# A change to a kernel

A Trainium2 kernel in raw Bass. Each change is traced through the code before it is run; then its result is given, and at the end why.

## The inputs

From the reference program:

~~~python
D_MODEL = 1024
BATCH = 1
SEQ = 256
DEPTH = 2
DEC_BATCH = 1
DEC_SEQ = 64
PAST_LEN = 512
CHUNK = 64
N_EVEN = (DEPTH + 1) // 2
N_ODD = DEPTH // 2
EPS = 1e-6
A_HEADS = 8
A_HEAD_DIM = 64
A_W = A_HEADS * A_HEAD_DIM
IDX_HEADS = 4
IDX_DIM = 64
TOPK_MAX = 256
Q_BLOCK = 64
N_BUCKETS = 32
MAX_DISTANCE = 128
B_HEADS = 4
B_KEY_DIM = 64
B_VAL_DIM = 128
B_KW = B_HEADS * B_KEY_DIM
B_VW = B_HEADS * B_VAL_DIM
B_GATE_RANK = 16
B_GATE_TAU = 16.0
C_HEADS = 8
C_HEAD_DIM = 128
C_W = C_HEADS * C_HEAD_DIM
CONV_WIDTH = 4
CONV_CH = 3 * C_W
D_FF = 2816
EVEN_SIZES = (A_W, A_W, A_W, IDX_HEADS * IDX_DIM, IDX_DIM, IDX_HEADS, B_KW, B_KW, B_VW, B_VW, B_GATE_RANK)
EVEN_IN = 3 * A_W + IDX_HEADS * IDX_DIM + IDX_DIM + IDX_HEADS + 2 * B_KW + 2 * B_VW + B_GATE_RANK
ODD_SIZES = (CONV_CH, C_W, C_HEADS, C_HEADS)
ODD_IN = CONV_CH + C_W + 2 * C_HEADS
kernel_name = 'streaming_dsa_gla_gdn_macaron_step'
~~~

The reference program's inputs, by name, type and shape:

~~~text
x_prompt: float32 [1, 256, 1024]
x_sample: float32 [1, 64, 1024]
cache_attn_k: float32 [1, 1, 512, 8, 64]
cache_attn_v: float32 [1, 1, 512, 8, 64]
cache_idx_k: float32 [1, 1, 512, 64]
state_gla: float32 [1, 1, 4, 64, 128]
state_delta: float32 [1, 1, 8, 128, 128]
state_conv: float32 [1, 1, 3, 3072]
ffn_norm: float32 [2, 2, 1024]
ffn_w_gate: float32 [2, 2, 1024, 2816]
ffn_w_up: float32 [2, 2, 1024, 2816]
ffn_w_down: float32 [2, 2, 2816, 1024]
mix_norm: float32 [2, 1024]
ev_w_in: float32 [1, 1024, 3412]
ev_q_norm: float32 [1, 64]
ev_k_norm: float32 [1, 64]
rel_bias: float32 [32, 8]
ev_gate_w2: float32 [1, 16, 256]
ev_gate_b2: float32 [1, 256]
ev_gla_norm: float32 [1, 128]
ev_w_out: float32 [1, 1024, 1024]
od_w_in: float32 [1, 1024, 4112]
od_conv_w: float32 [1, 4, 3072]
od_a_log: float32 [1, 8]
od_dt_bias: float32 [1, 8]
od_norm: float32 [1, 128]
od_w_out: float32 [1, 1024, 1024]
~~~

## The kernel

This version passes the check below. Parts that the changes do not touch are left out, as marked.

~~~python
from contextlib import ExitStack
import concourse.bass as bass
from concourse import mybir
ALU = mybir.AluOpType
ACT = mybir.ActivationFunctionType
F32 = mybir.dt.float32
F32R = mybir.dt.float32r
AX = mybir.AxisListType.X
P = 128
D = 1024
KT = D // P
TP, TS = 256, 64
T = TP + TS
# ... lines 14 to 16 left out
NCH = T // CH
# ... lines 18 to 20 left out
EPS = 1e-6
# ... lines 22 to 25 left out
A_H, A_D, A_PAIRS = 8, 64, 4
# ... lines 27 to 31 left out
C_H, C_D, C_PAIRS = 8, 128, 4
N_BUCKETS, MAX_DIST = 32, 128
# ... lines 34 to 45 left out
T_QI, T_KI, T_AB, T_Q, T_K, T_QB, T_KB, T_VB, T_V, T_RB = 0, 2, 3, 4, 8, 12, 14, 16, 20, 24
N_EV = 2 * len(EV_LOADS)
OD_TILES = list(range(8, 16)) + list(range(0, 8)) + list(range(16, 32))
N_OD = len(OD_TILES)
GU_FFN = [0, 22 + 14, 22 + 14 + 22, 22 + 14 + 22 + 22 + 16]
GU_EV = 22
# ... lines 52 to 57 stand in the diff
def bucket_runs():
    def bucket(rel):
        n, half = abs(rel), N_BUCKETS // 2
        exact = half // 2
        if n >= exact:
            j = max(j for j in range(half - exact + 1) if n ** exact >= exact ** exact * (MAX_DIST // exact) ** j)
            n = min(half - 1, exact + j)
        return n + (half if rel > 0 else 0)
# ... lines 66 to 73 left out
def build(nc, I, O):
    with ExitStack() as ctx:
# ... lines 76 to 79 left out
        PS = ctx.enter_context(nc.psum_tensor("PS", [P, 8 * 512], F32))
# ... lines 81 to 93 left out
        xT, _ = place("xT", KT, T)
# ... lines 95 to 102 left out
        rs, _ = place("rs", 1280)
# ... lines 104 to 110 left out
        def bank(b, n=512, at=0):
            return PS[:, b * 512 + at:b * 512 + at + n]
        def banks(b, m, n):
            return PS[:, b * 512:(b + m) * 512].rearrange("p (a c) -> p a c", a=m)[:, :, 0:n]
        def view(t, at, *dims):
            n = 1
            for d in dims:
                n *= d
            flat = t[:, at:at + n]
            if len(dims) == 1:
                return flat
            names = "abcd"[:len(dims)]
            return flat.rearrange(f"p ({' '.join(names)}) -> p {' '.join(names)}",
                                  **{n_: d for n_, d in zip(names, dims)})
        act = view(RA, 0, FT, T)
        squares = view(RA, 0, KT, T)
# ... lines 127 to 142 left out
        square = view(RB, n, T); n += T
# ... lines 144 to 193 left out
        Dm = view(RB, n, NCH, C_PAIRS, P); n += 2560
# ... lines 195 to 200 left out
        colG = view(RB, n, 2, NCH, C_PAIRS); n += 40
        egc = view(RB, n, NCH, C_PAIRS); n += 20
        ncol = view(RB, n, NCH, C_PAIRS); n += 20
        bhalf = view(RB, n, NCH, C_PAIRS); n += 20
        klc = view(RB, n, NCH, C_PAIRS); n += 20
# ... lines 206 to 209 left out
        cv = view(RB, n, 3, C_PAIRS, NCH, P); n += 24 * T
# ... lines 211 to 213 left out
        uT = view(RB, n, NCH, C_PAIRS, P); n += 2560
        At = view(RB, n, NCH, C_PAIRS, P); n += 2560
        Kl = view(RB, n, NCH, C_PAIRS, P); n += 2560
        lm_at = n
        Lm = view(RB, n, NCH, C_PAIRS, P); n += 2560
        Vb = Lm
        assert n <= high_at, n
        tT = view(RA, 0, NCH, C_PAIRS, P)
        yT = view(RA, 2560, NCH, C_PAIRS, P)
        vnew = view(RA, 5120, C_PAIRS, 2, P)
        Rr = view(RA, 6144, C_PAIRS, P)
# ... lines 225 to 236 left out
        tanh_g = view(rs, 0, 2, T)
        gated = view(rs, 640, 2, T)
# ... lines 239 to 263 left out
        sq_done, total_ready, norm_sum, norm_recip, norm_rstd, h_ready = (sem(s) for s in (
            "sq_done", "total_ready", "norm_sum", "norm_recip", "norm_rstd", "h_ready"))
        consts = sem("consts")
        params_in, x_in, caches_in, small_in, out_sem = (sem(s) for s in (
            "params_in", "x_in", "caches_in", "small_in", "out_sem"))
        pool_step, dve_step, act_step = sem("pool_step"), sem("dve_step"), sem("act_step")
# ... lines 270 to 314 left out
                if DN_FFN[f] <= n < DN_FFN[f] + KT:
                    return lo_done, halves_before(f, FT + n - DN_FFN[f] + 1)
            return dn_done, n + 1
        X_FFN = [0, 16, 24, 40]
        X_EV, X_OD = 8, 32
# ... lines 320 to 326 stand in the diff
        s = {k: sem("ev_" + k) for k in names.split()}
        names = ("evac ab_in ab_pe conv th silu zero_v masks g1 g2 g_rows col_pe cols_ready row_pe "
                 "row_used dexp sq sum recip rstd kq_ready kk_pe kk_used kt_evac vt_pe "
                 "vt_evac t1 u1_pe u1_evac bm y_pe y_evac t_pe u_pe t_upd u_upd cs_pe cs_evac eg qe ks_pe r_ready "
                 "vn_pe vn_evac o_pe s_pe s_upd osq osum orecip orstd osp zt og states ds_in gexp spread")
# ... lines 332 to 334 left out
        def _(sp):
            def load_gu(n):
                if n >= 2:
                    sp.wait_ge(*gu_free(n - 2))
                for dst, src in gu_source(n):
                    sp.dma_start(dst, src).then_inc(gu_loaded[n % 2], 16)
            def load_dn(n):
                if n >= 2:
                    sp.wait_ge(*dn_free(n - 2))
                dst, src = dn_source(n)
                sp.dma_start(dst, src).then_inc(dn_loaded[n % 2], 16)
            def ffn(f, following):
                wg, wu = ffn_w(I["ffn_w_gate"], f), ffn_w(I["ffn_w_up"], f)
                with sp.Fori(1, FT // 2) as i:
                    for slot in range(2):
                        sp.wait_ge(lo_done, halves_before(f, slot - 1) + 4 * i)
                        for j, w in enumerate((wg, wu)):
                            dst = gu[:, slot, j * 1024:(j + 1) * 1024].rearrange("p (k c) -> p k c", k=KT)
                            sp.dma_start(dst, w[:, :, bass.ds(256 * i + P * slot, P)]).then_inc(gu_loaded[slot], 16)
# ... lines 354 to 359 left out
                with sp.Fori(1, KT // 2) as i:
                    for slot in range(2):
                        sp.wait_ge(lo_done, halves_before(f, FT + slot - 1) + 4 * i)
                        sp.dma_start(dn[:, slot, :].rearrange("p (k c) -> p k c", k=FT),
                                     wd[:, :, bass.ds(256 * i + P * slot, P)]).then_inc(dn_loaded[slot], 16)
# ... lines 365 to 370 stand in the diff
            sp.dma_start(ipn, I["cache_idx_k"][0, 0].rearrange("(t p) d -> p t d", p=P)).then_inc(caches_in, 16)
            sp.dma_start(Sg5,
                         I["state_gla"][0, 0].rearrange("(a b) d e -> a (b d) e", b=2).rearrange("a q e -> q a e")).then_inc(caches_in, 16)
            sp.dma_start(w2[0:B_RANK, :], I["ev_gate_w2"][0]).then_inc(caches_in, 16)
            ffn(0, GU_EV)
# ... lines 376 to 379 left out
            sp.wait_ge(gu_done, GU_EV + len(EV_LOADS))
# ... lines 381 to 385 left out
            sp.wait_ge(x_upd, X_FFN[1] + 2)
            sp.wait_ge(out_sem, 16 * 8)
            sp.dma_start(Sd[:, 1, :, :], I["state_delta"][0, 0].rearrange("h d e -> d h e")).then_inc(o["ds_in"], 16)
            ffn(2, GU_OD)
            sp.wait_ge(x_upd, X_OD + 2)
            for at, c0, width in ((0, 4 * D, 16), (16, 4 * D, 16), (32, 4 * D + C_H, C_H)):
                sp.dma_start(wab[:, :, at:at + width],
# ... lines 393 to 397 left out
            sp.wait_ge(gu_done, GU_OD + 16)
# ... lines 399 to 404 left out
        def _(pe):
            mm, tr = pe.matmul, pe.transpose
            def prologue():
                pe.wait_ge(consts, 1)
                pe.wait_ge(x_in, 32)
                for i in range(3):
                    rows = P if i < 2 else TS
                    for half in range(2):
                        for k in range(4):
                            ins = tr(bank(2 * i + half)[:, k * P:k * P + rows],
                                     xnat[0:rows, i, (4 * half + k) * P:(4 * half + k + 1) * P], ident[0:rows, 0:rows])
                        ins.then_inc(pro_pe, 1)
                pe.wait_ge(params_in, 16 * 11)
                tr(bank(6)[:, 0:54], rs[0:54, 0:P], ident[0:54, 0:54])
                tr(bank(6)[:, 54:150], rs[0:96, P:2 * P], ident[0:96, 0:96])
                tr(bank(6)[:, 150:222], rs[0:72, 2 * P:3 * P], ident[0:72, 0:72]).then_inc(pro_pe, 1)
            def norm(r):
                if r == 0:
                    pe.wait_ge(pro_evac, 7)
                    for k in range(KT):
                        if k % 2 == 0:
                            pe.wait_ge(sq_done, k // 2 + 1)
                        ins = mm(bank(6, T), ones[:, :], squares[:, k, :], start=(k == 0), stop=(k == KT - 1))
# ... lines 428 to 495 left out
            def even():
# ... lines 497 to 507 left out
                for l in range(len(EV_LOADS)):
# ... lines 509 to 513 left out
                    if l == 5:
                        combine_x()
                    if l == 6:
                        raw_scores_y()
                    if l == 7:
                        combine_y()
# ... lines 520 to 527 stand in the diff
                attention()
                pe.wait_ge(s["ob_ready"], 4)
                pe.wait_ge(s["pv_evac"], 5)
                project_out(DN_EV, X_EV)
            def key_token_rows():
                pe.wait_ge(s["ev_evac"], T_KI + 1)
# ... lines 534 to 549 left out
            def combine_x():
                pe.wait_ge(s["raw_used"], 1)
                pe.wait_ge(s["dwi_ready"], 1)
# ... lines 553 to 561 left out
            def combine_y():
                pe.wait_ge(s["raw_used"], 2)
                pe.wait_ge(s["comb_used"], 1)
                weigh(4, bank(7)[CH:P, :], lambda p: rYS[:, p, 0:512])
                weigh(4, bank(4)[CH:P, 0:64], lambda p: rYS[:, p, 512:NK_S])
                weigh(1, bank(4)[0:CH, 128:256], lambda p: rY1[:, p, :], s["comb"])
            def head_sums(squared, free, n_free, done):
                pe.wait_ge(free, n_free)
                for p in range(4):
                    pe.wait_ge(squared, p + 1)
# ... lines 572 to 578 stand in the diff
            def token_rows():
                pe.wait_ge(s["ev_evac"], N_EV)
                pe.wait_ge(s["k_ready"], 4)
                pe.wait_ge(s["gate_used"], 1)
                for name, first, src, done in (("v", 0, T_V, s["vtr"]), ("k", 4, T_K, s["ktr"])):
                    for i in range(3):
# ... lines 585 to 589 left out
            def gla():
                pe.wait_ge(s["q_ready"], 8)
# ... lines 592 to 686 left out
                values(3)
                scores(4)
                turn(4)
                values(4)
            def odd():
                for l in range(16):
# ... lines 693 to 712 stand in the diff
                value_rows((4,))
                recurrence()
                pe.wait_ge(o["og"], NCH)
                project_out(DN_OD, X_OD)
            def gates():
                pe.wait_ge(o["ab_in"], 48)
# ... lines 719 to 730 left out
            def gate_rows(half):
                if half == 0:
                    pe.wait_ge(o["cols_ready"], 1)
                else:
                    pe.wait_ge(o["row_used"], 1)
                    pe.wait_ge(o["eg"], 1)
                for h in range(4):
                    ins = mm(bank(4 + h, T), ident[0:C_H, 4 * half + h:4 * half + h + 1].to_broadcast([C_H, P]),
                             growv(2)[0:C_H, :], start=True, stop=True)
                ins.then_inc(o["row_pe"], 1)
# ... lines 741 to 747 stand in the diff
                             start=True, stop=True)
                ins.then_inc(o["sum"], 1)
            def key_rstd(g):
                pe.wait_ge(o["rstd"], g + 1)
                if g:
                    pe.wait_ge(o["kq_ready"], g)
                for u in range(10):
                    ins = mm(PS[:, 2048 + u * P:2048 + (u + 1) * P], hcol[:, g, u:u + 1].to_broadcast([P, P]),
                             ident[:, :], start=True, stop=True)
                ins.then_inc(o["spread"], 1)
# ... lines 758 to 761 left out
            def key_products():
                pe.wait_ge(o["kq_ready"], 4)
                for c in range(NCH):
# ... lines 765 to 767 left out
                    for p in range(C_PAIRS):
# ... lines 769 to 772 left out
            def first_inverse():
                for c in range(NCH):
                    pe.wait_ge(o["t1"], c + 1)
                    if c == 0:
                        pe.wait_ge(o["kt_evac"], NCH)
                    else:
                        pe.wait_ge(o["u1_evac"], c)
                    for p in range(C_PAIRS):
                        ins = tr(bank(7)[:, p * P:(p + 1) * P], tT[:, c, p, :], ident[:, :])
                    ins.then_inc(o["u1_pe"], 1)
            def double_inverse(level):
                def y(c):
# ... lines 785 to 790 left out
                    for p in range(C_PAIRS):
                        ins = mm(bank(4 + m % 2)[:, p * P:(p + 1) * P], Dm[:, c, p, :], uT[:, c, p, :], start=True, stop=True)
                    ins.then_inc(o["y_pe"], 1)
                def tu(c):
# ... lines 795 to 798 left out
                    if level < 4:
                        if m:
                            pe.wait_ge(o["t_upd"], m)
                        for p in range(C_PAIRS):
# ... lines 803 to 806 left out
                    for p in range(C_PAIRS):
                        ins = mm(bank(7)[:, p * P:(p + 1) * P], tT[:, c, p, :], yT[:, c, p, :], start=True, stop=True)
                    ins.then_inc(o["u_pe"], 1)
                if level == 0:
                    pe.wait_ge(o["u1_evac"], NCH)
# ... lines 812 to 817 left out
            def value_rows(chunks):
                for c in chunks:
# ... lines 820 to 824 left out
                    for p in range(C_PAIRS):
                        ins = tr(bank(c % 4)[:, p * P:(p + 1) * P], cv[:, 2, p, c, :], ident[:, :])
                    ins.then_inc(o["vt_pe"], 1)
            def out_sums(n_):
                pe.wait_ge(o["osq"], n_ + 1)
                for p in range(C_PAIRS):
# ... lines 831 to 833 left out
            def out_rstd(n_):
# ... lines 835 to 837 left out
                for p in range(C_PAIRS):
# ... lines 839 to 841 left out
            def recurrence():
                pe.wait_ge(o["u_upd"], 5 * NCH)
                pe.wait_ge(o["vt_evac"], NCH)
                pe.wait_ge(o["qe"], C_PAIRS)
# ... lines 846 to 848 left out
                for n_, c in enumerate(CHUNK_ORDER):
# ... lines 850 to 854 left out
                    for p in range(C_PAIRS):
# ... lines 856 to 863 left out
                    for p in range(C_PAIRS):
                        ins = mm(bank(1)[:, p * P:(p + 1) * P], uT[:, c, p, :], Rr[:, p, :], start=True, stop=True)
# ... lines 866 to 869 left out
                    for p in range(C_PAIRS):
# ... lines 871 to 877 left out
                    for p in range(C_PAIRS):
# ... lines 879 to 895 left out
            def epilogue():
                pe.wait_ge(x_upd, X_FFN[3] + 2 + KT)
                for i in range(3):
                    rows = P if i < 2 else TS
                    for half in range(2):
                        for k in range(4):
                            ins = tr(bank(2 * i + half)[0:rows, k * P:(k + 1) * P],
                                     xT[:, 4 * half + k, i * P:i * P + rows], ident[:, :])
# ... lines 904 to 914 left out
        def _(sc):
            act_ = sc.activation
            steps = [0]
            def link(ins):
                steps[0] += 1
                ins.then_inc(act_step, 1)
                sc.wait_ge(act_step, steps[0])
            def copy(out, in_, scale=1.0):
                return act_(out, in_, ACT.Copy, scale=scale)
            def prologue():
# ... lines 925 to 930 left out
                for r0, r1, at, src in rows:
                    sc.dma_start(rs[r0:r1, at:at + P], src).then_inc(params_in, 16)
                for row, name in ((C_QN, "ev_q_norm"), (C_KN, "ev_k_norm")):
                    for par in range(2):
                        sc.dma_start(rs[row:row + 1, par * A_D:(par + 1) * A_D], I[name]).then_inc(params_in, 16)
# ... lines 936 to 939 left out
                for i in range(3):
                    n_ = P if i < 2 else TS
                    for half in range(2):
                        sc.wait_ge(pro_pe, 2 * i + half + 1)
                        copy(xT[:, 4 * half:4 * half + 4, i * P:i * P + n_],
                             bank(2 * i + half).rearrange("p (k c) -> p k c", k=4)[:, :, 0:n_]).then_inc(pro_evac, 1)
                sc.wait_ge(pro_pe, 7)
                copy(cols[:, 0:222], bank(6, 222)).then_inc(pro_evac, 1)
            def root(r):
                sc.wait_ge(norm_recip, r + 1)
                act_(rstd, rstd, ACT.Sqrt).then_inc(norm_rstd, 1)
            def split_gate_up(f, slot, c, i):
# ... lines 952 to 965 left out
                for j in range(2):
                    copy(w_parts[:, slot, 0, j * 1024:(j + 1) * 1024], gu[:, slot, j * 1024:(j + 1) * 1024])\
                        .then_inc(hi_done, 1)
            def split_down(f, slot, m, i):
# ... lines 970 to 975 left out
                for j in range(2):
                    w = slice(j * FT * P // 2, (j + 1) * FT * P // 2)
                    copy(w_parts[:, slot, 0, w], dn[:, slot, w]).then_inc(hi_done, 1)
            def split_mix(n, t):
# ... lines 980 to 984 left out
                for half in range(2):
                    if t >= 2 and half == 0:
# ... lines 987 to 989 left out
                    copy(w_mix[:, j, 0, half * 512:(half + 1) * 512].rearrange("p (k c) -> p k c", k=4),
                         raw[:, 4 * half:4 * half + 4, :]).then_inc(mix_hi, 1)
            def h_high(r, h32):
                for k in range(KT):
                    sc.wait_ge(h_made, KT * (r // 3) + k + 1)
                    copy(h_hi[:, k, :], h32[:, k, :]).then_inc(h_hi_done, 1)
            def ffn(f, gain, x_base):
                def tanh(slot, c, i):
                    sc.wait_ge(scaled, FT * f + 1 + c + 2 * i)
# ... lines 999 to 1009 stand in the diff
                with sc.Fori(0, FT // 2 - 1) as i:
                    split_gate_up(f, 0, 2, i)
                    tanh(1, 1, i)
                    split_gate_up(f, 1, 3, i)
                    tanh(0, 2, i)
# ... lines 1015 to 1022 left out
            def even():
                split_mix(GU_EV, 0)
                split_mix(GU_EV, 1)
                for p in range(A_PAIRS):
                    sc.wait_ge(s["kct_pe"], p + 1)
                    copy(kcT[:, p, :], bank(p)).then_inc(s["kct_evac"], 1)
                sc.wait_ge(s["kct_pe"], 5)
                copy(kiT[0:IDX_D, TP:TP + PAST], bank(7)[0:IDX_D, :])
                copy(kiT[IDX_D:P, TP:TP + PAST], bank(7)[0:IDX_D, :]).then_inc(s["kct_evac"], 1)
                root(NORM_EV)
                h_high(NORM_EV, h32_even)
                for l, tiles in enumerate(EV_LOADS):
                    for j, done in ((0, gu_half), (1, gu_done)):
# ... lines 1036 to 1039 left out
                        if T_VB <= t < T_VB + 4:
                            dst = vbx[:, (t - T_VB) // 2, :, (t % 2) * CH:(t % 2 + 1) * CH]
                            copy(dst, bank(t % 4, T).rearrange("p (c t) -> p c t", t=CH)).then_inc(s["ev_evac"], 1)
                        else:
                            copy(pr[0:w, t, :], bank(t % 4, T)[0:w, :]).then_inc(s["ev_evac"], 1)
# ... lines 1045 to 1049 left out
                    if l == 5:
                        for p in range(4):
                            sc.wait_ge(s["ev_evac"], T_Q + p + 1)
                            act_(sqE[:, p, :], pr[:, T_Q + p, :], ACT.Square).then_inc(s["qsq"], 1)
# ... lines 1054 to 1059 left out
                    if l == 9:
                        sc.wait_ge(s["qsum"], 1)
                        for p in range(4):
                            act_(sqE[:, p, :], pr[:, T_K + p, :], ACT.Square).then_inc(s["ksq"], 1)
                        sc.wait_ge(s["qk_recip"], 1)
                        act_(rs[:, 0:4 * T], rs[:, 0:4 * T], ACT.Sqrt).then_inc(s["qk_rstd"], 1)
                    if l == 11:
                        sc.wait_ge(s["qk_recip"], 2)
                        act_(rs[:, 0:4 * T], rs[:, 0:4 * T], ACT.Sqrt).then_inc(s["qk_rstd"], 1)
                sc.wait_ge(s["g_neg"], 1)
                link(act_(gx2, gx2, ACT.Exp))
                act_(gx2, gx2, ACT.Ln, bias=1.0).then_inc(s["g_ln"], 1)
                for name, dst, first in (("v", vtok, 0), ("k", ktok, 4)):
                    for i in range(3):
                        n_ = P if i < 2 else TS
                        sc.wait_ge(s[name + "tr"], i + 1)
                        copy(dst[0:n_, i, :], bank(first + i)[0:n_, :]).then_inc(s[name + "tok_evac"], 1)
# ... lines 1077 to 1084 left out
                copy(vp, PS[:, 0:1280].rearrange("p (u e) -> p u e", e=P)).then_inc(s["vp_evac"], 1)
                sc.wait_ge(s["kl_pe"], 1)
                copy(kl_bd, PS[:, 1536:2816].rearrange("p (a c e) -> p a c e", a=2, e=P)).then_inc(s["kl_evac"], 1)
                sc.wait_ge(s["go_pe"], 1)
                for p in range(B_PAIRS):
                    copy(oT[:, 4 + 2 * p:6 + 2 * p, :].rearrange("p a (c t) -> p c a t", t=CH),
# ... lines 1091 to 1093 left out
                act_(sqE, oT[:, 4:8, :], ACT.Square).then_inc(s["gsq"], 1)
# ... lines 1095 to 1097 left out
                act_(rs[:, 0:4 * T], rs[:, 0:4 * T], ACT.Sqrt).then_inc(s["grstd"], 1)
# ... lines 1099 to 1104 left out
                def turned(b):
# ... lines 1106 to 1109 left out
                    for kt, bk in enumerate([[4], [5], [4, 5], [4, 5], [5, 6, 7, 0, 1]][b]):
                        w = min(P, nk - kt * P)
                        ins = copy(pT[0:w, pt_slot(b) + kt, :], bank(bk)[0:w, :])
# ... lines 1113 to 1124 left out
            def odd():
                def tile_out(t):
# ... lines 1127 to 1130 left out
                    if t < 24:
                        if t >= 4:
                            sc.wait_ge(o["conv"], t - 3)
                        copy(qp[:, t % 4, 3:259], bank(t % 4, TP))
                        copy(qp[:, t % 4, 262:326], bank(t % 4)[:, TP:T]).then_inc(o["evac"], 1)
                    else:
                        copy(zT[:, t - 24, :], bank(t % 4, T)).then_inc(o["evac"], 1)
# ... lines 1138 to 1142 left out
                def square(g):
                    sc.wait_ge(o["silu"], 4 * g + 4)
                    if g:
                        sc.wait_ge(o["sum"], g)
                    act_(sq4, group(g), ACT.Square).then_inc(o["sq"], 1)
                def root(g):
                    sc.wait_ge(o["recip"], g + 1)
                    act_(hcol[:, g, :], hcol[:, g, :], ACT.Sqrt).then_inc(o["rstd"], 1)
# ... lines 1151 to 1154 left out
                    act_(growv(3)[0:C_H, :], growv(3)[0:C_H, :], ACT.Exp)
                    link(act_(growv(1)[0:C_H, :], growv(1)[0:C_H, :], ACT.Exp))
                    act_(growv(1)[0:C_H, :], growv(1)[0:C_H, :], ACT.Ln, bias=1.0).then_inc(o["g2"], 1)
                for t in range(N_OD):
                    tile_out(t)
                    if t == 1:
# ... lines 1161 to 1204 stand in the diff
                        sc.wait_ge(o["y_pe"], m + 1)
                        if level:
                            sc.wait_ge(o["u_pe"], m - NCH + 1)
                        copy(yT[:, c, :, :], bank(4 + m % 2).rearrange("p (a c) -> p a c", a=4)).then_inc(o["y_evac"], 1)
                sc.wait_ge(o["bm"], 25)
                for c in range(NCH):
                    sc.wait_ge(o["vt_pe"], c + 1)
                    for p in range(C_PAIRS):
                        ins = copy(Vb[:, c, p, :], bank(c % 4)[:, p * P:(p + 1) * P], bhalf[:, c, p:p + 1])
# ... lines 1214 to 1219 left out
                for n_, c in enumerate(CHUNK_ORDER):
# ... lines 1221 to 1223 left out
                    for par in range(2):
                        h = slice(par * CH, (par + 1) * CH)
                        ins = copy(vnew[h, :, par, :], bank(1)[h, :].rearrange("p (a e) -> p a e", a=4))
# ... lines 1227 to 1231 left out
                    copy(oT[:, :, c * CH:(c + 1) * CH], bank(2).rearrange("p (h t) -> p h t", t=CH))
                    act_(sqO, bank(2), ACT.Square).then_inc(o["osq"], 1)
                root_out(NCH - 1)
                sc.wait_ge(o["cs_pe"], 1)
                copy(csr[0:6, 0:2048], PS[0:6, 0:2048])
                copy(csr[0:6, 2048:3072], PS[0:6, 3072:4096]).then_inc(o["cs_evac"], 1)
            def epilogue():
                for i in range(3):
                    n_ = P if i < 2 else TS
                    for half in range(2):
                        sc.wait_ge(pro_pe, 7 + 2 * i + half + 1)
                        copy(ytok[0:n_, i, half * 512:(half + 1) * 512], bank(2 * i + half)[0:n_, :])\
# ... lines 1244 to 1253 left out
            root(NORM_OD)
# ... lines 1255 to 1260 left out
        def _(ve):
            tt, ts, stt, cp = ve.tensor_tensor, ve.tensor_scalar, ve.scalar_tensor_tensor, ve.tensor_copy
            steps = [0]
            def link(ins):
                steps[0] += 1
                ins.then_inc(dve_step, 1)
                ve.wait_ge(dve_step, steps[0])
            def mean_square_recip(r):
                ve.wait_ge(norm_sum, r + 1)
                link(ts(rstd, bank(6, T), 1.0 / D, EPS, ALU.mult, ALU.add))
                ve.reciprocal(rstd, rstd).then_inc(norm_recip, 1)
                ve.wait_ge(norm_rstd, r + 1)
            def norm(r, gain, h32, h_lo_):
                mean_square_recip(r)
                for k in range(KT + 1):
                    if k < KT:
                        stt(h32[:, k, :], xT[:, k, :], cols[:, gain + k:gain + k + 1], rstd, ALU.mult, ALU.mult)\
# ... lines 1278 to 1282 left out
            def split(f, raw, slot, c, i):
                for j in range(2):
                    half = raw[:, slot, j * raw.shape[2] // 2:(j + 1) * raw.shape[2] // 2]
                    w = slice(j * raw.shape[2] // 2, (j + 1) * raw.shape[2] // 2)
                    ve.wait_ge(hi_done, halves_before(f, c) + 1 + j + 4 * i)
                    tt(w_parts[:, slot, 1, w], half, w_parts[:, slot, 0, w].bitcast(F32), ALU.subtract).then_inc(lo_done, 1)
            def ffn(f, gain):
                act_hi_32 = act_hi[:, :].bitcast(F32)
                mids = (2 * FT + KT) * f
                def activate(slot, c, i):
# ... lines 1293 to 1297 left out
                    stt(gated[:, slot, :], tanh_g[:, slot, :], 1.0, gated[:, slot, :], ALU.add, ALU.mult)\
# ... lines 1299 to 1307 left out
                def residual(slot, m, i):
# ... lines 1309 to 1312 left out
                    stt(xm, tanh_g[:, slot, :], 0.25, xm, ALU.mult, ALU.add).then_inc(x_upd, 1)
                xf = xT[:, :, :].rearrange("p k t -> p (k t)")
                for k in range(KT):
                    ve.wait_ge(h_hi_done, KT * NORM_FFN[f] + k + 1)
                    stt(h_lo[:, k, :], xT[:, k, :], cols[:, gain + k:gain + k + 1], h_hi[:, k, :].bitcast(F32),
# ... lines 1318 to 1338 left out
            def residual(base_dn):
                for m in range(KT):
                    ve.wait_ge((dn_half, dn_done)[m % 2], half_count(base_dn, m))
                    tt(xT[:, m, :], bank(4 + m % 2, T), xT[:, m, :], ALU.add).then_inc(x_upd, 1)
# ... lines 1343 to 1346 left out
            def even():
# ... lines 1348 to 1370 left out
                tt(dwi, istk.unsqueeze(1).to_broadcast([P, 10, CH]),
                   wcol.rearrange("p c a -> p (c a)").unsqueeze(2).to_broadcast([P, 10, CH]), ALU.mult)\
                    .then_inc(s["dwi_ready"], 1)
# ... lines 1374 to 1377 left out
                def penalty(pen, work):
                    ts(pen[0:CH, :], work, TAKEN, -BIG, ALU.not_equal, ALU.mult)
                    return ts(pen[CH:P, :], work, TAKEN, -BIG, ALU.not_equal, ALU.mult)
# ... lines 1381 to 1384 left out
                cp(workX[0:CH, 0:192], bank(7)[0:CH, 0:192]).then_inc(s["comb_used"], 1)
                ve.wait_ge(s["comb_used"], 1)
# ... lines 1387 to 1390 left out
                cp(workY[CH:P, 0:512], bank(7)[CH:P, :])
                cp(workY[CH:P, 512:NK_S], bank(4)[CH:P, 0:64])
                cp(workY[0:CH, 0:128], bank(4)[0:CH, 128:256]).then_inc(s["comb_used"], 1)
                ve.wait_ge(s["comb_used"], 2)
                take8(workY, TOP_P // 8)
# ... lines 1396 to 1402 stand in the diff
                take8(workY, left // 2)
                ve.wait_ge(s["qk_rstd"], 1)
                ve.wait_ge(s["zero"], 2)
                for p in range(A_PAIRS):
                    for par in range(2):
                        h = slice(par * A_D, (par + 1) * A_D)
                        ins = stt(qbd[h, :, p, par * CH:(par + 1) * CH],
                                  pr[h, T_Q + p, :].rearrange("p (c t) -> p c t", t=CH), cols[h, C_QN:C_QN + 1],
                                  rs[h, p * T:(p + 1) * T].rearrange("p (c t) -> p c t", t=CH), ALU.mult, ALU.mult)
                        ins.then_inc(s["q_ready"], 1)
                ve.wait_ge(s["q_ready"], 8)
                head_rstd(s["ksum"], 2)
                take8(workY, left - left // 2)
                link(penalty(penS, workY[CH:P, :]))
                ve.wait_ge(s["qk_rstd"], 2)
                for p in range(A_PAIRS):
                    stt(pr[:, T_K + p, :], pr[:, T_K + p, :], cols[:, C_KN:C_KN + 1], rs[:, p * T:(p + 1) * T],
                        ALU.mult, ALU.mult).then_inc(s["k_ready"], 1)
                ve.wait_ge(s["gate_pe"], 1)
                for j in range(2):
                    ins = ts(gx[:, j, :], bank(4 + j, T), cols[:, C_B2 + j:C_B2 + j + 1], None, ALU.add)
                ins.then_inc(s["gate_used"], 1)
                ve.wait_ge(s["gate_used"], 1)
                stt(gx2, gx, -1.0, gx, ALU.mult, ALU.min).then_inc(s["g_neg"], 1)
                ve.wait_ge(s["g_ln"], 1)
                link(stt(gx, gx, 0.0, gx2, ALU.min, ALU.subtract))
                for p in range(B_PAIRS):
                    for c in range(NCH):
                        w = slice(c * CH, (c + 1) * CH)
                        ins = ve.tensor_tensor_scan(gB[:, p, w], ones[:, 0:CH], gx[:, p, w], 0.0, ALU.mult, ALU.add)
# ... lines 1433 to 1460 left out
                for c in (4, 0, 1, 2, 3):
                    src, dst = (5, 6) if c == 4 else (c, c + 1)
                    for p in range(B_PAIRS):
                        u = p * NCH + c
                        ins = stt(Sg(dst)[:, p, :], Sg(src)[:, p, :], es[:, p, c:c + 1], PS[:, u * P:(u + 1) * P],
                                  ALU.mult, ALU.add)
# ... lines 1467 to 1470 left out
                link(ts(view(rs, 0, 4, T), banks(0, 4, T), 1.0 / B_V, EPS, ALU.mult, ALU.add))
                ve.reciprocal(rs[:, 0:4 * T], rs[:, 0:4 * T]).then_inc(s["grecip"], 1)
# ... lines 1473 to 1475 left out
                stt(th, th, 1.0, pr[:, T_RB:T_RB + 4, :].rearrange("p a b -> p (a b)"), ALU.add, ALU.mult)
                link(stt(oT[:, 4:8, :], oT[:, 4:8, :], cols[:, C_GLA:C_GLA + 1], view(rs, 0, 4, T), ALU.mult, ALU.mult))
# ... lines 1478 to 1480 left out
                def logits(b):
# ... lines 1482 to 1488 left out
                    if b < 4:
# ... lines 1490 to 1492 left out
                        ins = stt(L, src, A_D ** -0.5, biasT[:, :, k0:NK_S], ALU.mult, ALU.add)
                    else:
                        nk = NK_S
                        stt(L[:, :, 0:512], PS[:, 0:2048].rearrange("p (a c) -> p a c", a=4), A_D ** -0.5,
                            biasT[:, :, 0:512], ALU.mult, ALU.add)
                        ins = stt(L[:, :, 512:NK_S], bank(4, 256).rearrange("p (a c) -> p a c", a=4), A_D ** -0.5,
                                  biasT[:, :, 512:NK_S], ALU.mult, ALU.add)
                    ins.then_inc(s["l_done"], 1)
                    ve.wait_ge(s["l_done"], b + 1)
                    if b:
                        pen = (None, pen1, pen2, pen3, penS)[b]
                        link(tt(L, L, pen.unsqueeze(1).to_broadcast([P, A_PAIRS, nk]), ALU.add))
                    link(ve.tensor_reduce(mx[:, b, 0, :], L, AX, ALU.max))
                    ts(mx[:, b, 1, :], mx[:, b, 0, :], -1.0, None, ALU.mult).then_inc(s["nmx"], 1)
# ... lines 1507 to 1512 left out
                def heads_out(b):
                    ve.wait_ge(s["pv_pe"], b + 1)
                    for par in range(2):
                        h = slice(par * A_D, (par + 1) * A_D)
# ... lines 1517 to 1538 left out
            def odd():
# ... lines 1540 to 1543 left out
                ts(g[3], bank(4, T)[32:32 + C_H, :], -80.0, -1.0, ALU.max, ALU.mult)
                link(ts(g[0], bank(4, T)[0:C_H, :], cols[0:C_H, 223:224], None, ALU.add))
                stt(g[1], g[0], -1.0, g[0], ALU.mult, ALU.min).then_inc(o["g1"], 1)
                ve.wait_ge(o["g2"], 1)
                link(ts(g[3], g[3], 1.0, None, ALU.add))
                ve.reciprocal(g[3], g[3])
                link(stt(g[0], g[0], 0.0, g[1], ALU.max, ALU.add))
                link(ts(g[0], g[0], cols[0:C_H, 224:225], -1.0, ALU.mult, ALU.mult))
                for c in range(NCH):
                    w = slice(c * CH, (c + 1) * CH)
                    ins = ve.tensor_tensor_scan(g[2][:, w], ones[0:C_H, 0:CH], g[0][:, w], 0.0, ALU.mult, ALU.add)
                ins.then_inc(o["g_rows"], 1)
                def conv(t):
# ... lines 1557 to 1563 left out
                    link(ts(c_, buf[:, 0:323], cols[:, C_CONV + tile_:C_CONV + tile_ + 1], None, ALU.mult))
                    for j in range(1, 4):
                        at = C_CONV + 24 * j + tile_
                        ins = stt(c_, buf[:, j:j + 323], cols[:, at:at + 1], c_, ALU.mult, ALU.add)
# ... lines 1568 to 1570 left out
                def silu(t):
# ... lines 1572 to 1574 left out
                    for c0, c1, at in ((0, 4, 0), (4, 5, TP + 3)):
                        ins = stt(dst[:, c0:c1, :], th2[:, t % 2, at:at + CH * (c1 - c0)].rearrange("p (c t) -> p c t", t=CH),
                                  1.0, cring[:, t % 4, at:at + CH * (c1 - c0)].rearrange("p (c t) -> p c t", t=CH),
                                  ALU.add, ALU.mult)
                    ins.then_inc(o["silu"], 1)
                def columns():
                    ve.wait_ge(o["col_pe"], 1)
                    for par in range(2):
                        ins = cp(colG[par * CH:(par + 1) * CH, :, :, :].rearrange("p w c a -> p (w c) a"),
                                 bank(6, 80)[0:CH, :].rearrange("p (u h) -> p u h", h=8)[:, :, par:8:2])
                    ins.then_inc(o["cols_ready"], 1)
# ... lines 1586 to 1592 stand in the diff
                       banks(4, 4, T).rearrange("p h (c t) -> p h c t", t=CH)[:, :, :, CH - 1])
                    for pp in range(2):
                        p = 2 * half + pp
                        for c in range(NCH):
                            row = banks(4 + 2 * pp, 2, T)[:, :, c * CH:(c + 1) * CH]
                            for dst, mask in ((At, maskI), (Dm, maskS)):
                                ins = stt(dst[:, c, p, :].rearrange("p (a t) -> p a t", a=2), row, colG[:, 0, c, p:p + 1],
                                          mask.rearrange("p (a t) -> p a t", a=2), ALU.subtract, ALU.add)
                    if half == 1:
# ... lines 1602 to 1607 left out
                def head_rstd(g_):
                    ve.wait_ge(o["sum"], g_ + 1)
                    link(ts(hcol[:, g_, :], bank(7)[:, 10 * g_:10 * g_ + 10], 0.25, EPS, ALU.mult, ALU.add))
                    ve.reciprocal(hcol[:, g_, :], hcol[:, g_, :]).then_inc(o["recip"], 1)
                def unit_heads(g_):
                    ve.wait_ge(o["spread"], g_ + 1)
                    scale = 0.5 if g_ < 2 else 0.5 * C_D ** -0.5
                    c_ = group(g_)
                    stt(c_, c_, scale, PS[:, 2048:2048 + 4 * T], ALU.mult, ALU.mult).then_inc(o["kq_ready"], 1)
                    ve.wait_ge(o["kq_ready"], g_ + 1)
                for t in range(24):
# ... lines 1619 to 1646 stand in the diff
                for c in range(NCH):
                    ve.wait_ge(o["kk_pe"], c + 1)
                    for p in range(C_PAIRS):
                        ins = stt(Lm[:, c, p, :], bank(4)[:, p * P:(p + 1) * P], colG[:, 1, c, p:p + 1], Dm[:, c, p, :],
                                  ALU.mult, ALU.mult)
                    ins.then_inc(o["kk_used"], 1)
                    tt(At[:, c, :, :], bank(5).rearrange("p (a c) -> p a c", a=4), At[:, c, :, :], ALU.mult)\
                        .then_inc(o["kk_used"], 1)
                ve.wait_ge(o["eg"], 2)
                for p in range(C_PAIRS):
                    c_ = cv[:, 0, p, :, :].rearrange("p c (a t) -> p c a t", a=2)
                    tt(c_, c_, expG[:, 2 * p:2 * p + 2, :].rearrange("p a (c t) -> p c a t", t=CH), ALU.mult)\
                        .then_inc(o["qe"], 1)
                for c in range(NCH):
                    ve.wait_ge(o["kk_used"], 2 * NCH)
                    link(tt(tT[:, c, :, :], Lm[:, c, :, :], lev[:, 0:1, :].to_broadcast([P, C_PAIRS, P]), ALU.mult))
                    tt(tT[:, c, :, :], ident[:, :].unsqueeze(1).to_broadcast([P, C_PAIRS, P]), tT[:, c, :, :],
                       ALU.subtract).then_inc(o["t1"], 1)
                for level in range(5):
                    for c in range(NCH):
                        m = level * NCH + c
                        ve.wait_ge(o["u_pe"], m + 1)
                        if level == 0:
                            ve.wait_ge(o["t1"], NCH)
                            ve.wait_ge(o["u1_evac"], NCH)
# ... lines 1672 to 1675 left out
                        tt(uT[:, c, :, :], uT[:, c, :, :], bank(7).rearrange("p (a c) -> p a c", a=4), ALU.subtract)\
                            .then_inc(o["u_upd"], 1)
                def out_norm(n_):
                    ve.wait_ge(o["osum"], n_ + 1)
                    link(ts(ocol[:, n_, :], bank(7)[:, 4 * n_:4 * n_ + 4], 1.0 / C_D, EPS, ALU.mult, ALU.add))
# ... lines 1681 to 1688 left out
                for n_, c in enumerate(CHUNK_ORDER):
# ... lines 1690 to 1693 left out
                    for p in range(C_PAIRS):
                        ins = stt(Rr[:, p, :], bank(0)[:, p * P:(p + 1) * P], ncol[:, c, p:p + 1], Vb[:, c, p, :],
                                  ALU.mult, ALU.add)
# ... lines 1697 to 1702 left out
                    for h in range(C_H):
                        ins = stt(state_after(c)[:, h, :], state_before(c)[:, h, :], es8[:, h, c:c + 1],
                                  bank(3 + h // 4)[:, (h % 4) * P:(h % 4 + 1) * P], ALU.mult, ALU.add)
                    ins.then_inc(o["s_upd"], 1)
                    if n_ == 0:
                        ve.wait_ge(o["zt"], 1)
                        link(stt(zth, zth, 1.0, zT, ALU.add, ALU.mult))
# ... lines 1710 to 1727 left out
        def _(po):
            steps = [0]
            def link(ins):
                steps[0] += 1
                ins.then_inc(pool_step, 1)
                po.wait_ge(pool_step, steps[0])
# ... lines 1734 to 1763 left out
            def squares_of(r, x_base):
                for k in range(KT):
                    po.wait_ge(x_upd, x_base - KT + k + 3)
                    if k:
                        link(po.tensor_tensor(square, xT[:, k, :], xT[:, k, :], ALU.mult))
                        ins = po.tensor_tensor(total, total, square, ALU.add)
                    else:
                        ins = po.tensor_tensor(total, xT[:, k, :], xT[:, k, :], ALU.mult)
# ... lines 1772 to 1774 left out
            def split_mix(n, t):
                j = t % 2
                raw = gu[:, n % 2, :].rearrange("p (k c) -> p k c", k=KT)[:, :, j * P:(j + 1) * P]
                for half in range(2):
                    w = slice(half * 512, (half + 1) * 512)
                    po.wait_ge(mix_hi, mix_halves(n) + 2 * j + half + 1)
                    po.tensor_tensor(w_mix[:, j, 1, w].rearrange("p (k c) -> p k c", k=4),
                                     raw[:, 4 * half:4 * half + 4, :],
# ... lines 1783 to 1837 left out
            for level in range(5):
                for c in range(NCH):
# ... lines 1840 to 1844 left out
                    po.tensor_tensor(Dm[:, c, :, :], Lm[:, c, :, :],
                                     lev[:, level + 1:level + 2, :].to_broadcast([P, C_PAIRS, P]), ALU.mult)\
# ... lines 1847 to 1879 left out
~~~

## The check

Each version is built for the chip and then run in the instruction-level simulator with its race detector on. The run must end, and the outputs must be finite and agree with the reference within bounds. A version can fail by a data race, a semaphore race, a deadlock, NaN or inf, wrong values, a read of memory that it has not written, or a refusal by the build. The simulator fills memory that was never written with NaN and refuses most reads of bytes that still belong to an earlier tile. The race detector takes semaphore waits and drains, with what follows from them, as order. Queue order serves between TensorE's matmuls and transposes, except in the row-tile case below; on another engine it does not order a compute instruction's write after an earlier compute instruction's read, whatever the distance. It also counts as data races, when nothing orders them, two engines on one PSUM bank and 32-partition quadrant, reads included; two matmuls from different row tiles of one tiling mode into one bank and quadrant; and two Pool instructions in which different Q7 cores both read or both write the same 16 partitions, the cores being counted from each operand's start partition. A wait on an engine's compute instruction covers its earlier compute instructions. Most reads of SBUF or PSUM bytes last written under another tensor's name are refused, padding included.

## Change 1, to the kernel above

~~~diff
--- before.py
+++ after.py
@@ -52,6 +52,7 @@
 GU_OD = 80
 DN_FFN = [0, 12, 20, 32]
 DN_EV, DN_OD = 8, 28
+SUMS_AFTER, RSTD_AFTER = (6, 7, 9, 10), (8, 9, 11, 12)
 CHUNK_ORDER = (0, 4, 1, 2, 3)
 N_GU = 118
 N_DN = 40
@@ -320,7 +321,7 @@
         NORM_FFN = [0, 2, 3, 5]
         NORM_EV, NORM_OD = 1, 4
         names = ("ev_evac kct_pe kct_evac kw_pe kw_evac idx_prep raw raw_used comb "
-                 "comb_used dwi_ready qsq ksq qsum ksum qk_recip qk_rstd q_ready k_ready gate_pe gate_used g_neg "
+                 "comb_used qk_read dwi_ready qsq ksq qsum ksum qk_recip qk_rstd q_ready k_ready gate_pe gate_used g_neg "
                  "g_ln g_args g_exps bds_ready zero ktr ktok_evac vtr vtok_evac ga_pe abd_ready vp_pe vp_evac "
                  "kl_pe kl_evac su_pe sg_ready go_pe go_evac gsq gsum grecip grstd sil_t ob_ready qk_pe l_done nmx "
                  "exps_done p_ready pt_pe pt_evac pv_pe pv_evac bias_out bias_in")
@@ -365,6 +366,7 @@
             sp.dma_start(xnat[:, 0:2, :], I["x_prompt"][0].rearrange("(i p) d -> p i d", p=P)).then_inc(x_in, 16)
             sp.dma_start(xnat[0:TS, 2, :], I["x_sample"][0]).then_inc(x_in, 16)
             load_gu(0)
+            sp.wait_ge(params_in, 16 * 11)
             load_gu(1)
             sp.dma_start(kcn, I["cache_attn_k"][0, 0].rearrange("(t p) h d -> p t (h d)", p=P)).then_inc(caches_in, 16)
             sp.dma_start(vcache, I["cache_attn_v"][0, 0].rearrange("(t p) h d -> p t (h d)", p=P)).then_inc(caches_in, 16)
@@ -520,8 +522,8 @@
                     if l == 8:
                         head_sums(s["qsq"], s["comb_used"], 2, s["qsum"])
                     if l == 9:
-                        head_sums(s["ksq"], s["qk_recip"], 1, s["ksum"])
-                    if l == 10:
+                        head_sums(s["ksq"], s["qk_read"], 1, s["ksum"])
+                    if l == 12:
                         gate()
                 token_rows()
                 gla()
@@ -572,7 +574,7 @@
                     ins = mm(bank(4 + p, T), halves[:, :], sqE[:, p, :], start=True, stop=True)
                 ins.then_inc(done, 1)
             def gate():
-                pe.wait_ge(s["qk_recip"], 2)
+                pe.wait_ge(s["qk_read"], 2)
                 for j in range(2):
                     ins = mm(bank(4 + j, T), w2[0:B_RANK, j * P:(j + 1) * P], pr[0:B_RANK, T_AB, :], start=True, stop=True)
                 ins.then_inc(s["gate_pe"], 1)
@@ -693,20 +695,19 @@
                     project_in(GU_OD + l, 2 * l, h_lo_odd, o["evac"])
                     if l == 0:
                         gates()
-                    if l == 1:
+                    if l == 2:
                         gate_columns()
-                    if l == 2:
+                    if l == 3:
                         gate_rows(0)
-                    if l == 3:
+                    if l == 5:
                         gate_rows(1)
-                    if l in (5, 6, 8, 9):
-                        key_sums((5, 6, 8, 9).index(l))
-                    if l in (7, 8, 10, 11):
-                        key_rstd((7, 8, 10, 11).index(l))
-                    if l == 12:
+                    if l in SUMS_AFTER:
+                        key_sums(SUMS_AFTER.index(l))
+                    if l in RSTD_AFTER:
+                        key_rstd(RSTD_AFTER.index(l))
+                    if l == 13:
                         key_products()
-                    if l == 14:
-                        first_inverse()
+                first_inverse()
                 value_rows(range(4))
                 for level in range(5):
                     double_inverse(level)
@@ -741,7 +742,6 @@
             def key_sums(g):
                 if g == 0:
                     pe.wait_ge(o["row_used"], 2)
-                    pe.wait_ge(o["eg"], 2)
                 pe.wait_ge(o["sq"], g + 1)
                 for u in range(10):
                     ins = mm(bank(7)[:, 10 * g + u:10 * g + u + 1], sq4[:, u * P:(u + 1) * P], ones[:, 0:1],
@@ -999,11 +999,12 @@
                     act_(tanh_g[:, slot, :], gated[:, slot, :], ACT.Tanh, scale=0.5).then_inc(tanh_done, 1)
                 if f == 0:
                     sc.wait_ge(pro_evac, 7)
-                    for j in range(4):
-                        act_(squares[:, 2 * j:2 * j + 2, :], xT[:, 2 * j:2 * j + 2, :], ACT.Square).then_inc(sq_done, 1)
                 sc.wait_ge(x_upd, x_base + 2)
                 for k in range(KT):
                     copy(h_hi[:, k, :], xT[:, k, :], cols[:, gain + k:gain + k + 1]).then_inc(h_hi_done, 1)
+                if f == 0:
+                    for j in range(4):
+                        act_(squares[:, 2 * j:2 * j + 2, :], xT[:, 2 * j:2 * j + 2, :], ACT.Square).then_inc(sq_done, 1)
                 split_gate_up(f, 1, 1, 0)
                 root(NORM_FFN[f])
                 tanh(0, 0, 0)
@@ -1161,44 +1162,33 @@
                         gates()
                     if t and t <= 24:
                         silu_tanh(t - 1)
-                    if t == 3:
+                    if t == 6:
                         sc.wait_ge(o["cols_ready"], 1)
                         act_(egc, colG[:, 0, :, :], ACT.Exp).then_inc(o["gexp"], 1)
-                    if t in (6, 8):
-                        half = t // 2 - 3
+                    if t in (8, 12):
+                        half = t // 4 - 2
                         sc.wait_ge(o["row_pe"], half + 1)
                         act_(expG[:, 4 * half:4 * half + 4, :], banks(4, 4, T), ACT.Exp).then_inc(o["eg"], 1)
-                    if t == 9:
+                    if t == 14:
                         sc.wait_ge(o["row_used"], 2)
                         act_(es8, gl, ACT.Exp)
                         act_(klc, klc, ACT.Exp)
                         act_(Dm, Dm, ACT.Exp, scale=-1.0)
                         act_(At, At, ACT.Exp).then_inc(o["dexp"], 1)
-                    if t == 11:
-                        square(0)
-                    if t == 13:
-                        root(0)
-                        square(1)
-                    if t == 15:
-                        root(1)
-                    if t == 17:
-                        square(2)
-                    if t == 19:
-                        root(2)
-                        square(3)
-                    if t == 21:
-                        root(3)
-                    if t == 25:
+                    if t in (9, 14, 16, 20):
+                        square((9, 14, 16, 20).index(t))
+                    if t in (15, 17, 21, 23):
+                        root((15, 17, 21, 23).index(t))
+                    if t == 28:
                         for c in range(NCH):
                             sc.wait_ge(o["kk_pe"], c + 1)
                             for p in range(C_PAIRS):
                                 ins = copy(Kl[:, c, p, :], bank(6)[:, p * P:(p + 1) * P], klc[:, c, p:p + 1])
                             ins.then_inc(o["kt_evac"], 1)
-                    if t == 29:
-                        sc.wait_ge(o["qe"], C_PAIRS)
-                        for c in range(NCH):
-                            sc.wait_ge(o["u1_pe"], c + 1)
-                            copy(uT[:, c, :, :], bank(7).rearrange("p (a c) -> p a c", a=4)).then_inc(o["u1_evac"], 1)
+                sc.wait_ge(o["qe"], C_PAIRS)
+                for c in range(NCH):
+                    sc.wait_ge(o["u1_pe"], c + 1)
+                    copy(uT[:, c, :, :], bank(7).rearrange("p (a c) -> p a c", a=4)).then_inc(o["u1_evac"], 1)
                 for level in range(5):
                     for c in range(NCH):
                         m = level * NCH + c
@@ -1396,7 +1386,8 @@
                 penalty(pen1, workY[0:CH, 0:128])
                 def head_rstd(summed, n_):
                     ve.wait_ge(summed, 1)
-                    link(ts(view(rs, 0, 4, T), banks(4, 4, T), 1.0 / A_D, EPS, ALU.mult, ALU.add))
+                    ts(view(rs, 0, 4, T), banks(4, 4, T), 1.0 / A_D, EPS, ALU.mult, ALU.add).then_inc(s["qk_read"], 1)
+                    ve.wait_ge(s["qk_read"], n_)
                     ve.reciprocal(rs[:, 0:4 * T], rs[:, 0:4 * T]).then_inc(s["qk_recip"], 1)
                 left = TOP_S // 8 - TOP_P // 8
                 head_rstd(s["qsum"], 1)
@@ -1586,7 +1577,7 @@
                     ve.wait_ge(o["cols_ready"], 1)
                     ts(bhalf, colG[:, 1, :, :], 0.5, None, ALU.mult)
                 def differences(half):
-                    ve.wait_ge(o["row_pe"], half + 1)
+                    ve.wait_ge(o["eg"], half + 1)
                     if half == 0:
                         ve.wait_ge(o["masks"], 1)
                     cp(gl[:, 4 * half:4 * half + 4, :],
@@ -1619,28 +1610,18 @@
                     conv(t)
                     if t:
                         silu(t - 1)
-                    if t == 2:
+                    if t == 5:
                         columns()
-                    if t == 4:
+                    if t == 8:
                         differences(0)
-                    if t == 6:
+                    if t == 12:
                         differences(1)
-                    if t == 12:
-                        head_rstd(0)
-                    if t == 14:
-                        head_rstd(1)
-                    if t == 16:
-                        unit_heads(0)
-                    if t == 18:
-                        unit_heads(1)
-                        head_rstd(2)
-                    if t == 20:
-                        head_rstd(3)
-                    if t == 22:
-                        unit_heads(2)
-                    if t == 23:
-                        unit_heads(3)
+                    if t in (14, 16, 20, 22):
+                        head_rstd((14, 16, 20, 22).index(t))
+                    if t in (18, 20, 23):
+                        unit_heads((18, 20, 23).index(t))
                 silu(23)
+                unit_heads(3)
                 ve.wait_ge(o["gexp"], 1)
                 stt(ncol, egc, -1.0, colG[:, 1, :, :], ALU.mult, ALU.mult)
                 ve.wait_ge(o["dexp"], 1)
~~~

### Trace

1. Hunks in order.
 - Constants `SUMS_AFTER` and `RSTD_AFTER` are added.
 - Semaphore `qk_read` is added.
 - SP waits `params_in` for 16*11 before `load_gu(1)`.
 - PE even part: `head_sums` for ksq and `gate` wait on `qk_read`, and `gate` moves from l=10 to l=12 (banks 4 to 7).
 - PE odd part: `gate_columns` moves to l=2, `gate_rows` to 3 and 5, sums to 6,7,9,10, rstd to 8,9,11,12, `key_products` to 13. `first_inverse` moves behind the loop.
 - `key_sums(0)` loses its wait on `eg` 2.
 - ACT ffn 0: `squares` moves behind the `h_hi` copies.
 - ACT odd part: items move to t = 6, 8/12, 14, 9/14/16/20, 15/17/21/23 and 28. The `uT` copies move behind the loop.
 - DVE `head_rstd` (even) increments `qk_read`.
 - `differences` waits `eg` instead of `row_pe`.
 - DVE odd items move to 5, 8, 12, 14/16/20/22, 18/20/23 and after `silu(23)`.

2. SP wait. The 11 parameter DMAs are issued on the ACT queue in its prologue, and PE already waits for the same 176. The ACT prologue's printed waits concern `pro_pe`, which comes from x and these parameters, not from gu slot 1. No cycle shows.

3. `qk_read`. Does PE overwrite banks 4 to 7 too early? The `ts(... banks(4, 4, T) ...)` itself carries `.then_inc(s["qk_read"], 1)`, so the value arrives when that read has completed. DVE waits `n_` = 1, then 2, before the reciprocal of `rs`, so the dropped `link` is replaced one for one. PE's waits of 1 and 2 match. ACT's Sqrt still waits `qk_recip`.

4. `gate` at l=12. Does l=12 exist? `GU_FFN` gives 14 loads for the even part, so l runs to 13. DVE reaches `qk_read` 2 before it waits `gate_pe`, and ACT's l=11 wait is `qk_recip` 2, also earlier on DVE. `token_rows` waits `gate_used` afterwards, so the order holds on the printed lines.

5. `squares` after `h_hi`. Both read xT, and `pro_evac` 7 is waited first. The new order only adds the wait on `x_upd` 2 ahead of `sq_done`. The lines that make the first two `x_upd` increments are left out, so whether they need `sq_done` cannot be read; nothing printed suggests it. `root(0)` still follows the squares.

6. `differences` and bank sharing. ACT's `expG` read and DVE's read of banks 4 to 7 are now ordered: ACT increments `eg`, DVE waits `eg` half+1. `row_used` 2 therefore follows `eg` 2, and `key_sums(0)` with only `row_used` 2 keeps bank 7 clear of both readers. The lines incrementing `row_used` are left out.

7. Odd loop, early trips. PE load l yields tiles 2l and 2l+1.
 - `col_pe` after tile 5, DVE `columns` at t=5, ACT waits at t=6: forward.
 - `gate_rows(0)` after tile 7, ACT t=8 gives `eg` 1, DVE t=8.
 - `gate_rows(1)` after tile 11 needs `row_used` 1 and `eg` 1; ACT t=12 gives `eg` 2, DVE t=12 gives `row_used` 2.
 - `key_sums(0)` sits after tile 13 and needs `sq` 1 (ACT t=9, `silu` 4).
 
 `square(0)` now precedes the second `row_pe`. Whether `sq4` shares bytes with `growv` is on left-out lines, so this stays open.

8. Middle trips.
 - `square(1)` at ACT t=14 needs `sum` 1 (l=6).
 - DVE t=14 gives `recip` 1; ACT t=15 gives `rstd` 1; `key_rstd(0)` is at l=8; DVE t=18 gives `kq_ready` 1.
 - l=9: `key_sums(2)` needs `sq` 3 (ACT t=16), and `key_rstd(1)` needs `rstd` 2 (ACT t=17) and `kq_ready` 1 (DVE t=18). Tiles 18 and 19 already exist.
 - l=10: `sq` 4 comes from ACT t=20, tile 20 exists.
 - l=11: `rstd` 3 (ACT t=21) and `kq_ready` 2 (DVE t=20).
 - l=12: `rstd` 4 (ACT t=23) and `kq_ready` 3 (DVE t=23).
 
 Each helper needs only tiles that PE has already issued.

9. Last group. DVE's `unit_heads(3)` follows `silu(23)`, which needs ACT t=24 and tile 24; that tile is from l=12. `kq_ready` 4 arrives. PE at l=13 has issued tiles 26 and 27 and enters `key_products`. Per chunk it fills bank 6, which ACT drains by `copy(Kl[:, c, p, :], bank(6)[:, p * P:(p + 1) * P], ...)`, ending with `.then_inc(o["kt_evac"], 1)`. The same bank 6, columns 0 to 511, serves all five chunks. Does PE need ACT between chunks?

10. The three lines after `for c in range(NCH):` in `key_products` are left out, but the drained bank index does not depend on c. Chunk 1's write of bank 6 must therefore follow chunk 0's `kt_evac`; otherwise it would overwrite unread values and collide with the ACT read. The Trainium skill's PSUM page gives no hardware arbitration there, and the passing version must have that order. So chunk 1 waits on `kt_evac` >= 1.

11. Where does ACT produce `kt_evac`? Under `if t == 28:`, after `tile_out(28)` in the same trip. `tile_out(28)` copies `bank(t % 4, T)` = bank 0 into `zT[:, 4, :]`, so it must wait for PE's tile 28. Tile 28 belongs to load l=14, `project_in(GU_OD + 14, 28, ...)`, which follows `key_products` in PE's program. The cycle is: PE chunk 1 at l=13 needs `kt_evac` 1; ACT needs tile 28; PE issues tile 28 only after all five chunks. PE keeps matmuls in program order, so nothing overtakes.

12. Check against the old numbers: `key_products` at l=12 had tiles 24 and 25, and ACT served at t=25, so no later tile was needed. The old `first_inverse` at l=14 paired with t=29 likewise. The new pair needs t at most 27 and has 28. The other moved items tolerate a later t because their PE helper needs only tiles that PE has already issued.

13. After the loop, `first_inverse` and the `uT` copies run on PE and ACT with no projection between. `qe` comes from DVE after `kk_used`. That pairing would hold, but it is not reached.

14. Weighing. The cycle of steps 9 to 11 holds on every schedule and rests on bank 6 being reused and tile 28 coming from l=14. If the unseen wait were absent, the same place would overwrite unread values instead. The aliasing question of step 7 is only possible. The forecast is a hang, with PE stopped at chunk 1 of `key_products` and ACT stopped in `tile_out(28)`.

Verdict before the run: it deadlocks (chance of passing: 5 in 100).

### Result

The version failed with a data race.

~~~text
PsumBankConflict: PSUM bank conflict (core 0): PE WRITE(PS) and the earlier DVE READ(PS) both use PSUM bank 7, partitions 0-31, and nothing orders them: the earlier instruction is DVE instruction #1016 and engine PE is only synchronized with DVE instructions through #1004.
Prior Instruction I-8353 : DVE TensorScalarPtr wait:S[od_sum]>=1 out=[dt.float32@RB_54_set+29080:[[29300, 128], [1, 10]]] in=[dt.float32@PS_set+3584:[[4096, 128], [1, 10]], 0.25, 0.000001] op0=AluOpType.mult reverse0=False op1=AluOpType.add reverse1=False apply_transpose=False is_tensor_scalar_addr=False is_scalar_tensor_tensor=False is_tensor_tensor_scan=False negate_second_output=False  update:S[dve_step]++1
Current Instruction I-3740 :  PE Matmult wait:S[od_sq]>=2 out=[dt.float32@PS_set+3594:[[4096, 128], [1, 1]]] in=[dt.float32@ones_56_set:[[128, 128], [1, 1]], dt.float32@RA_53_set+1292:[[7040, 128], [1, 128]]] start_tensor_calc=True stop_tensor_calc=True tile_size=(128, 128) tile_position=(0, 0) 
~~~

## Trying a fix

DVE #1016 reads bank 7 from 3584, ten columns: `head_rstd(0)`, after `sum` 1. The PE write at 3594 waits `sq` 2: `key_sums(1)`, the same bank and quadrant. Formerly t == 13 ran `root(0)`, which waits `recip` 1, before `square(1)`, so `sq` 2 carried the read. The change puts `square(1)` at t = 14 and `root(0)` at 15. Groups 2 and 3 slip alike: `square` at 16 and 20, `root` at 17 and 21. `key_sums(g)` must itself wait `recip` g; one wait there covers all three and keeps the new schedule. Trace steps 9 to 11 name a further fault: `Kl` at t = 28 waits for tile 28, while bank 6's reuse at l = 13 likely needs `kt_evac`. Tile 27 is the last issued, so t must be 27.

~~~diff
--- before.py
+++ after.py
@@ -743,4 +743,6 @@
                 if g == 0:
                     pe.wait_ge(o["row_used"], 2)
+                if g:
+                    pe.wait_ge(o["recip"], g)
                 pe.wait_ge(o["sq"], g + 1)
                 for u in range(10):
@@ -1180,5 +1182,5 @@
                     if t in (15, 17, 21, 23):
                         root((15, 17, 21, 23).index(t))
-                    if t == 28:
+                    if t == 27:
                         for c in range(NCH):
                             sc.wait_ge(o["kk_pe"], c + 1)
~~~

The reciprocal behind `recip` g follows the read of bank 7, so each later sum is ordered. The new waits add no cycle on printed lines: `recip` 1, 2 and 3 come at DVE t = 14, 16 and 20, while PE has issued tiles up to 15, 19 and 21. At t = 27 ACT can drain bank 6 while PE stands in l = 13. The main risk is byte sharing on left-out lines by moved items, not yet reached in the failed run. Chance of passing: 82 in 100.

The patched version passed the check.

The run confirms that the patched version passes the simulator's check; it was not run on a chip. The `recip` wait cures the race. It orders slightly more than the race asks: the later sums, and whatever PE has queued behind them, wait for DVE's reciprocal too, although only DVE's read of bank 7 has to be over. "must itself wait `recip` g" is therefore too strong: any wait that follows that read would serve. The hunk for t = 27 was not tested alone, and its need rests on left-out waits in `key_products`. "so t must be 27" is too strong: the tile order shows only that t is at most 27.

## Why change 1 failed

The deciding rule is that two engines on one bank and quadrant need an order between them, disjoint columns included. It stands in the check's text and in the Trainium skill's PSUM page, which also reports `PSUM_COLLISION` and wrong reads, so a chip would be harmed whenever the two overlap in time. Before the change `root` ahead of `square` in ACT's program protected these lines.

For the separate fault at t = 28 the rule is that a helper may wait only for an engine that can reach its answer without a tile issued after that helper. The old l=12 with t=25 kept it.

The trace in hindsight. Step 8 stopped short. Its pairings of waits hold, but it set "`square(1)` at ACT t=14" next to "ACT t=15 gives `rstd` 1" and tested only whether each wait can be met, not what `sq` 2 still proves about DVE's read of bank 7. Step 6 asked about that bank for `key_sums(0)` alone, and step 12 declared that the other moved items tolerate a later t, which is false for the order on bank 7. The removed lines `root(0)` then `square(1)` under `if t == 13:`, beside `bank(7)[:, 10 * g_:10 * g_ + 10]`, show the lost order.

The cycle of steps 9 to 11 is a separate fault, inferred from the reuse of bank 6, since the waits in `key_products` and `tile_out` are left out. The patched version serves bank 6 at t = 27, whose tile belongs to l=13, so it does not have that cycle. The pass agrees with the finding without proving it: no run had the race mended and t = 28 kept, and the failing version stopped at the race. Step 14 ranked the hang first without having looked for this race.

To carry over. When a change swaps two steps on one engine (here `square` before `root`), list what each later wait proved through the old order, and check every reader of a shared PSUM bank against the next write into it, disjoint columns included.
